# A change to a kernel

A Trainium2 kernel in raw Bass. Each change is traced through the code before it is run; then its result is given, and at the end why.

## The inputs

From the reference program:

~~~python
D_MODEL = 1024
BATCH = 1
SEQ = 256
DEPTH = 2
N_RET_HEADS = 4
RET_HEAD_DIM = 128
RET_WIDTH = N_RET_HEADS * RET_HEAD_DIM
POOL_WINDOWS = (2, 4, 8, 16)
POOL_GROUP_DIM = 128
POOL_WIDTH = len(POOL_WINDOWS) * POOL_GROUP_DIM
MIX_WIDTH = RET_WIDTH + POOL_WIDTH
IN_WIDTH = 4 * RET_WIDTH + POOL_WIDTH
CHUNK = 128
ROPE_BASE = 10000.0
CONV_WIDTH = 31
D_FF = -(-8 * D_MODEL // (3 * 256)) * 256
EPS = 1e-6
N_EVEN = (DEPTH + 1) // 2
N_ODD = DEPTH // 2
N_MIXERS = 2
CONV_WIDTH_2 = 3
HEAD_DIM = 64
N_Q_HEADS = D_MODEL // HEAD_DIM
N_KV_HEADS = 4
GROUP = N_Q_HEADS // N_KV_HEADS
WINDOW = 128
BLOCK = 128
D_FF_2 = ((8 * D_MODEL // 3 + 255) // 256) * 256
QKV_WIDTH = (N_Q_HEADS + 2 * N_KV_HEADS) * HEAD_DIM
N_CONV_LAYERS = (DEPTH + 1) // 2
N_ATTN_LAYERS = DEPTH // 2
_drawn_inputs = setup_inputs
def setup_inputs(seed=0):
    out = dict(first_inputs(seed))
    for name, value in second_inputs(seed + 1).items():
        if name != "x":
            out[name + "_2"] = value
    return out
def setup_inputs(seed=0):
    import zlib
    import numpy as np
    out = dict(_drawn_inputs(seed))
    spreads = {}
    factors = {'conv_b_pw1': 7.315,
     'conv_b_dw': 3.604,
     'conv_ln_b': 7.818,
     'conv_b_pw2': 4.713,
     'attn_q_gain_2': 5.508,
     'attn_k_gain_2': 7.588,
     'attn_sinks_2': 74.83}
    for name, (base, spread) in spreads.items():
        noise = np.random.default_rng([zlib.crc32(name.encode()), seed]).standard_normal(out[name].shape)
        drawn = base * np.exp(spread * noise) if base else spread * noise
        out[name] = __import__('jax').numpy.asarray(drawn.astype(out[name].dtype))
    for name, factor in factors.items():
        out[name] = (out[name] * factor).astype(out[name].dtype)
    return out
~~~

## The kernel

This version passes the check below. Parts that the changes do not touch are left out, as marked.

~~~python
from contextlib import ExitStack
import numpy as np
import concourse.bass as bass
from concourse import mybir
F32 = mybir.dt.float32
F32R = mybir.dt.float32r
I32 = mybir.dt.int32
ALU = mybir.AluOpType
ACT = mybir.ActivationFunctionType
AX = mybir.AxisListType
P = 128
D = 1024
T = 256
KD = D // P
FF = 2816
KF = FF // P
EPS = 1e-6
PIECE = 1024
# ... lines 19 to 44 stand in the diff
P2 = float(np.float32(np.round((TWO_PI - P1) * 2.0**17) / 2.0**17))
P3 = float(np.float32(np.round((TWO_PI - P1 - P2) * 2.0**27) / 2.0**27))
P4 = float(np.float32(TWO_PI - P1 - P2 - P3))
MAGIC = 1.5 * 2.0**23
HALF_PI = float(np.float32(np.pi / 2))
PI_IN = 3.1415925
G_QK, G_V, G_U, G_G, G_MO = 0, 64, 96, 128, 160
G_F0, G_PW1, G_PW2, G_F1 = 224, 752, 880, 944
G_CI, G_CO, G_F2 = 1472, 1664, 1728
G_Q0, G_KV, G_Q1, G_WO, G_F3 = 2256, 2288, 2320, 2352, 2416
TILES = 2944
PIECES = TILES // 8
G_FFN = (G_F0, G_F1, G_F2, G_F3)
UP_TILES = 16 * KF
def _marks():
    at = set(range(7, TILES, 8))
# ... lines 61 to 67 left out
def upto(g):
    assert g in MARKS
    return int(MARKED[g])
def stretch(ap, axis, n):
    shape = list(ap.shape)
    shape.insert(axis, n)
    return ap.unsqueeze(axis).broadcast_to(shape)
def halves(ap):
    return ap.rearrange("p (a b) -> p a b", a=2)
# ... lines 77 to 84 left out
ADD_AT = tally((i, 14 if i == 4 else 7) for i in range(8))
# ... lines 86 to 94 left out
    return KD * i + k + 1
def f_done(s, n):
    return FH_AT[s] + n + 1
UP_BANKS = (0, 1, 6, 2)
PAIRS = (0, 6, 4)
DOWN_BANKS = (3, 7, 6)
OUT_BANKS = (2, 3, 4, 5)
# ... lines 102 to 108 stand in the diff
        order += [("w", p, 0), ("w", p, 1)]
        if p < 6:
            order += [("s", p + 2, 0), ("s", p + 2, 1)]
        order.append(("v", p, 0))
        if p in (1, 2):
            order.append(("t", p + 1, 0))
    free = (0, 1, 6, 7)
    at = {key: free[n % 4] for n, key in enumerate(order)}
    before = {key: order[n - 4] if n >= 4 else None for n, key in enumerate(order)}
    return at, before
ATT_BANK, ATT_BEFORE = att_banks()
class Own:
    def __init__(self, sem):
        self.sem, self.n = sem, 0
    def mark(self, instruction):
# ... lines 124 to 130 stand in the diff
            return ctx.enter_context(nc.sbuf_tensor(name, shape, dt))
        def sem(name):
            return ctx.enter_context(nc.semaphore(name))
        raw_t = sb("raw_t", [P, RAW, CHUNK])
        hi_t = sb("hi_t", [P, RING, PIECE], F32R)
        lo_t = sb("lo_t", [P, RING, PIECE], F32R)
        h = sb("h", [P, KD, T])
        x2 = sb("x2", [P, KD, 2, T], F32R)
        f2 = sb("f2", [P, KF, 2, T], F32R)
        xh, xl, fh, fl = x2[:, :, 0, :], x2[:, :, 1, :], f2[:, :, 0, :], f2[:, :, 1, :]
        cst = sb("cst", [P, NCONST])
        col = sb("col", [P, NCOL])
        row = sb("row", [P, NROW])
        pw = sb("pw", [P, 4, P])
        one = sb("one", [P, P])
        mh = sb("mh", [P, 32])
        rbc = sb("rbc", [P, T])
        rb2 = sb("rb2", [P, T])
        ssum = sb("ssum", [P, T])
        sq = sb("sq", [P, 2, T])
        dg4 = sb("dg", [P, 4, P])
        st = sb("st", [P, 6, 2])
        ssum2 = sb("ssum2", [P, T])
        gg = sb("gg", [P, KD])
        scr = sb("scr", [P, SCR])
        banks = ctx.enter_context(nc.psum_tensor("banks", [P, 8, 512], F32))
        ident = cst[:, C_ID:C_ID + P]
        s_first, s_raw = sem("first"), [sem(f"raw{i}") for i in range(RAW)]
        s_x0, s_x1, s_cst, s_col0, s_col = sem("x0"), sem("x1"), sem("cst"), sem("col0"), sem("col")
        s_row, s_pw, s_pos, s_out = sem("row"), sem("pw"), sem("pos"), sem("out")
        s_hi, s_lo, s_tiles = sem("hi"), sem("lo"), sem("tiles")
        s_h, s_xh, s_xl, s_sq, s_ssum = sem("h"), sem("xh"), sem("xl"), sem("sq"), sem("ssum")
        s_one, s_mh, s_gg = sem("one"), sem("mh"), sem("gg")
        s_col_sums, s_mean, s_pow = sem("col_sums"), sem("mean"), sem("pow")
        s_dg, s_spread, s_rbc = sem("dg"), sem("spread"), sem("rbc")
        s_fh, s_fl = sem("fh"), sem("fl")
        dv, pl = Own(sem("dve_own")), Own(sem("pool_own"))
        def colv(name, i):
            return col[:, COLS[name] + i:COLS[name] + i + 1]
        def scratch(off, n):
            return scr[:, off:off + n]
# ... lines 172 to 180 left out
        def sync_program(e):
            e.dma_start(h[:, 0:2, :], xT[:, 0:2, :]).then_inc(s_x0, 16)
            e.dma_start(raw_t[:, 0, 0:PIECE], w[0, :, 0:PIECE]).then_inc(s_first, 16)
            e.dma_start(h[:, 2:8, :], xT[:, 2:8, :]).then_inc(s_x1, 16)
            e.dma_start(raw_t[:, 0, PIECE:CHUNK], w[0, :, PIECE:CHUNK]).then_inc(s_raw[0], 16)
            e.dma_start(col[:, FIRST_COLS:NCOL], cols[:, FIRST_COLS:NCOL]).then_inc(s_col, 16)
            load_chunk(e, 1)
            e.dma_start(cst[:, :], consts).then_inc(s_cst, 16)
            load_chunk(e, 2)
            e.dma_start(pw[:, :, :], poolw).then_inc(s_pw, 16)
# ... lines 191 to 196 stand in the diff
            e.wait_ge(s_out, 16 * KD)
        def raw_of(p):
            return raw_t[:, p // 2 % RAW, (p % 2) * PIECE:(p % 2 + 1) * PIECE]
        def arrived(e, p):
            if p == 0:
                e.wait_ge(s_first, 16)
            else:
                e.wait_ge(s_raw[p // 2 % RAW], 16 * (p // 2 // RAW + 1))
        def split_hi(e, p):
            arrived(e, p)
            if p >= RING:
                e.wait_ge(s_tiles, upto(8 * (p - RING) + 7))
            e.activation(hi_t[:, p % RING, :], raw_of(p), ACT.Copy).then_inc(s_hi, 1)
        def split_lo(e, p):
            if p >= RING:
                e.wait_ge(s_tiles, upto(8 * (p - RING) + 7))
            e.wait_ge(s_hi, p + 1)
            e.tensor_tensor(lo_t[:, p % RING, :], raw_of(p), hi_t[:, p % RING, :].bitcast(F32),
                            ALU.subtract).then_inc(s_lo, 1)
        hi_next, lo_next = [RING - 1], [RING - 1]
        def hi_to(e, c):
            while hi_next[0] < PIECES and 8 * (hi_next[0] - 4) + 3 <= c:
                split_hi(e, hi_next[0])
                hi_next[0] += 1
        def lo_to(e, c):
            while lo_next[0] < PIECES and 8 * (lo_next[0] - 3) + 3 <= c:
                split_lo(e, lo_next[0])
                lo_next[0] += 1
        def act_xh(e, i, k):
            if i:
                e.wait_ge(s_h, h_done(i, k))
            e.activation(xh[:, k, :], h[:, k, :], ACT.Copy, scale=gain(i, k)).then_inc(s_xh, 1)
        def dve_xl(e, i, k):
            e.wait_ge(s_xh, x_done(i, k))
            e.scalar_tensor_tensor(xl[:, k, :], h[:, k, :], gain(i, k), xh[:, k, :].bitcast(F32), ALU.mult,
                                   ALU.subtract).then_inc(s_xl, 1)
        def act_square(e, i, k):
            two = i == 4
            for n, (dst, by) in enumerate(((ssum, {}), (ssum2, {"scale": colv("fin_g", k)}))[:1 + two]):
                if k == 0:
                    if i and n == 0:
                        e.wait_ge(s_col_sums, i)
                    e.activation(dst[:, :], h[:, 0, :], ACT.Square, **by).then_inc(s_sq, 1)
                else:
                    add = ADD_AT[i] + (k - 1) * (1 + two) + n
                    if add >= 2:
                        e.wait_ge(s_ssum, add - 1)
                    e.activation(sq[:, add % 2, :], h[:, k, :], ACT.Square, **by).then_inc(s_sq, 1)
        def dve_square(e, i, k):
# ... lines 246 to 248 left out
            for n, dst in enumerate((ssum, ssum2)[:1 + two]):
                add = ADD_AT[i] + (k - 1) * (1 + two) + n
                if add > ADD_AT[i] + n:
                    e.wait_ge(s_ssum, add - two)
                e.wait_ge(s_sq, SQ_AT[i] + k * (1 + two) + n + 1)
                e.tensor_tensor(dst[:, :], dst[:, :], sq[:, add % 2, :], ALU.add).then_inc(s_ssum, 1)
# ... lines 255 to 259 left out
        def tile(e, g, dst, k, parts, first, last, arrives=None):
            slot, r = piece(e, g)
            c = slice(r * P, (r + 1) * P)
            if r == 0:
                e.wait_ge(s_hi, g // 8 + 1)
            if arrives:
                e.wait_ge(*arrives[0])
            e.matmul(dst, hi_t[:, slot, c], parts[:, k, 0, :], start=first, stop=False, skip_group_check=True)
            if arrives:
                e.wait_ge(*arrives[1])
            e.matmul(dst, hi_t[:, slot, c], parts[:, k, 1, :], start=False, stop=False, skip_group_check=True)
            if r == 0:
                e.wait_ge(s_lo, g // 8 + 1)
            m = e.matmul(dst, lo_t[:, slot, c], parts[:, k, 0, :], start=False, stop=last, skip_group_check=True)
            if g in MARKS:
                m.then_inc(s_tiles, 1)
        def broad_run(e, g, to, ks, parts, last_k, arrives=None):
# ... lines 277 to 287 stand in the diff
                e.wait_ge(s_lo, at)
            for j in range(n):
                slot, r = piece(e, g + j)
                m = e.matmul(banks[:, to[j], 0:T], lo_t[:, slot, r * P:(r + 1) * P], parts[:, ks[j], 0, :],
                             start=False, stop=ks[j] == last_k, skip_group_check=True)
                assert j == n - 1 or g + j not in MARKS
            if g + n - 1 in MARKS:
                m.then_inc(s_tiles, 1)
        def strip(e, g, dsts, k, first, last, arrives=None):
            slot, r = piece(e, g)
            c = slice(r * P, (r + 4) * P)
            for i in range(2):
# ... lines 300 to 302 left out
                if arrives and i == 0:
                    e.wait_ge(*arrives[0])
                e.matmul(dsts[i], xh[:, k, t], hi_t[:, slot, c], start=first, stop=False, skip_group_check=True)
                if arrives and i == 0:
                    e.wait_ge(*arrives[1])
# ... lines 308 to 311 left out
            if g + 3 in MARKS:
                m.then_inc(s_tiles, 1)
        def x_of(i, k):
            return (s_xh, x_done(i, k)), (s_xl, x_done(i, k))
        def f_of(s, n):
            return (s_fh, f_done(s, n)), (s_fl, f_done(s, n))
        def plain(e, dst, lhs, rhs, start=True, stop=True):
            return e.matmul(dst, lhs, rhs, start=start, stop=stop, skip_group_check=True)
        def pe_col_sums(e, i):
            ps = banks[:, rms_bank(i), :]
            e.wait_ge(s_ssum, squares_in(i))
            for n, sums in enumerate((ssum, ssum2)[:2 if i == 4 else 1]):
                for a in range(2):
                    m = plain(e, ps[:, 2 * n + a:2 * n + a + 1], sums[:, a * P:(a + 1) * P], one[:, 0:1])
            m.then_inc(s_col_sums, 1)
# ... lines 327 to 332 left out
        def pool_pow(e, i):
            e.wait_ge(s_mean, i + 1)
            e.tensor_tensor(st[:, 1, :], st[:, 0, :], mh[:, 0:2], ALU.pow).then_inc(s_pow, 1)
        def dve_dg(e, i):
            e.wait_ge(s_pow, i + 1)
            for n in range(4 if i == 4 else 2):
                src = st[:, 3 if i == 4 and n < 2 else 1, n % 2:n % 2 + 1]
                e.tensor_scalar(dg4[:, n, :], ident, src, None, ALU.mult).then_inc(s_dg, 1)
        def pe_spread(e, i):
            n = 4 if i == 4 else 2
            e.wait_ge(s_dg, DG_AT[i] + n)
            plain(e, banks[:, rms_bank(i), 0:n * P], one[:, :],
                  dg4[:, 0:n, :].rearrange("p a b -> p (a b)")).then_inc(s_spread, 1)
        def dve_rbc(e, i):
            e.wait_ge(s_spread, RBC_AT[i] + 1)
            e.tensor_copy(rbc[:, :], banks[:, rms_bank(i), 0:T]).then_inc(s_rbc, 1)
# ... lines 349 to 351 left out
        s_ring = [scratch(1536 + n * T, T) for n in range(2)]
        m_ring = [scratch(2048 + n * T, T) for n in range(2)]
        b_ring = [scratch(2560 + n * 512, 512) for n in range(2)]
        def pair_of(u, half):
            return banks[:, PAIRS[u % 3]:PAIRS[u % 3] + 2, half * T:(half + 1) * T]
        def pe_ffn(e, f):
# ... lines 358 to 364 stand in the diff
                for t in range(2):
                    if u == 2 and t == 0:
                        pe_col_sums(e, i)
                    broad_run(e, g0 + 16 * u + 8 * t, [PAIRS[u % 3] + t] * KD, range(KD), x2, KD - 1)
                    if u == 2 and t == 1:
                        pe_spread(e, i)
            for n in range(KD):
                if n >= 3:
                    e.wait_ge(s_h, h_done(i + 1, n - 3))
                bank, k = DOWN_BANKS[n % 3], 0
# ... lines 375 to 383 stand in the diff
            def gate(u):
                e.wait_ge(s_silu, KF * f + u + 1)
                e.tensor_tensor(m_ring[u % 2], s_ring[u % 2], t_ring[u % 3][:, T:2 * T], ALU.mult).then_inc(s_gated, 1)
            def low(u):
                e.wait_ge(s_fh, f_done(s, u))
                e.tensor_tensor(fl[:, u, :], m_ring[u % 2], fh[:, u, :].bitcast(F32), ALU.subtract).then_inc(s_fl, 1)
            def add(u):
                e.wait_ge(s_side, KF * f + u + 1)
                e.tensor_tensor(halves(t_ring[u % 3]), pair_of(u, 0), halves(b_ring[u % 2]), ALU.add).then_inc(s_up, 1)
# ... lines 393 to 399 left out
            for u in range(KF):
# ... lines 401 to 404 left out
                both = halves(t_ring[u % 3])
                e.wait_ge(s_up, KF * f + u + 1)
                e.tensor_tensor(both, both, stretch(rbc[:, :], 1, 2), ALU.mult).then_inc(s_scaled, 1)
# ... lines 408 to 415 left out
            for n in range(KD):
                c = g0 + UP_TILES + KF * (n + 1)
                lo_to(e, c)
                e.wait_ge(s_tiles, upto(c - 1))
# ... lines 420 to 422 left out
                e.tensor_tensor(h[:, n, :], ps[:, T:2 * T], h[:, n, :], ALU.add).then_inc(s_h, 1)
# ... lines 424 to 430 left out
        def act_ffn(e, f):
            i, g0, s = 2 * f + 1, G_FFN[f], 2 * f + 1
            def high(u):
                e.wait_ge(s_gated, KF * f + u + 1)
                e.activation(fh[:, u, :], m_ring[u % 2], ACT.Copy).then_inc(s_fh, 1)
            def side(u):
                e.wait_ge(s_tiles, upto(g0 + 16 * max(u, 1) + 15))
                if u >= 2:
                    e.wait_ge(s_up, KF * f + u - 1)
                e.activation(halves(b_ring[u % 2]), pair_of(u, 1), ACT.Copy).then_inc(s_side, 1)
# ... lines 441 to 470 left out
        def pe_out_block(e, s, g0, n_outer, order, j, n):
            dst = banks[:, OUT_BANKS[j // 2], (j % 2) * T:(j % 2 + 1) * T]
# ... lines 473 to 481 left out
        def dve_out(e, s, g0, n_outer, bias=None):
# ... lines 483 to 487 left out
            for pair in range(4):
# ... lines 489 to 492 left out
                if bias is None:
                    both = h[:, 2 * pair:2 * pair + 2, :]
# ... lines 495 to 664 left out
        def act_retention(e):
# ... lines 666 to 682 left out
            for half in range(2):
                e.wait_ge(s_pp, half + 1)
                for a in range(2):
                    gi = 2 * half + a
                    e.activation(fh[:, 4 + gi, :], banks[:, 6 + half, a * T:(a + 1) * T], ACT.Copy,
                                 scale=colv("pool_s", gi)).then_inc(s_fh, 1)
# ... lines 689 to 696 left out
        def dve_retention(e):
# ... lines 698 to 744 left out
            for pr in range(2):
                e.wait_ge(s_pv, pr + 1)
                e.tensor_copy(oT[:, 2 * pr:2 * pr + 2, :], halves(banks[:, pr, :])).then_inc(s_oT, 1)
            for half in range(2):
                e.wait_ge(s_fh, f_done(0, 2 * half + 1))
                for a in range(2):
                    gi = 2 * half + a
                    e.scalar_tensor_tensor(fl[:, 4 + gi, :], banks[:, 6 + half, a * T:(a + 1) * T], colv("pool_s", gi),
                                           fh[:, 4 + gi, :].bitcast(F32), ALU.mult, ALU.subtract).then_inc(s_fl, 1)
            for pr in range(2):
                lo_to(e, G_MO + 4 + 8 * pr)
                e.wait_ge(s_mu, pr + 1)
                both = oT[:, 2 * pr:2 * pr + 2, :]
                e.scalar_tensor_tensor(both, halves(banks[:, pr, :]), -1.0 / P, both, ALU.mult, ALU.add).then_inc(s_d, 1)
            lo_to(e, G_MO + 20)
            e.wait_ge(s_var, 1)
            e.tensor_scalar(gst[:, 0:8], banks[:, 6, 0:8], 1.0 / P, EPS, ALU.mult, ALU.add).then_inc(s_gmean, 1)
# ... lines 762 to 767 left out
            def low(hd):
                e.wait_ge(s_fh, f_done(0, 4 + hd))
                e.tensor_tensor(fl[:, hd, :], oT[:, hd, :], fh[:, hd, :].bitcast(F32), ALU.subtract).then_inc(s_fl, 1)
            for pr in range(2):
                e.wait_ge(s_gsp, pr + 1)
                e.wait_ge(s_osq, pr + 1)
                both = oT[:, 2 * pr:2 * pr + 2, :]
# ... lines 775 to 783 left out
        def pool_retention(e):
# ... lines 785 to 787 left out
            at = 0
            e.wait_ge(s_cst, 16)
            for gi in range(4):
                e.wait_ge(s_u, gi // 2 + 1)
                cur = up[:, gi, :]
                for s in range(gi + 1):
                    sh = 1 << s
                    low = 2 * sh - 1
                    dst = wide[at % 2]
                    if read[at % 2]:
                        e.wait_ge(s_y, read[at % 2])
                    e.wait_ge(pl.sem, pl.n)
                    pl.mark(e.tensor_tensor(dst[:, low:UPW], cur[:, low:UPW], cur[:, low - sh:UPW - sh], ALU.add))
                    read[at % 2] = 0
                    cur = dst
                    at += 1
                e.wait_ge(pl.sem, pl.n)
                e.tensor_tensor(cur[:, 16:32], cur[:, 16:32], cst[:, C_COR + 16 * gi:C_COR + 16 * gi + 16],
                                ALU.mult).then_inc(s_win, 1)
# ... lines 807 to 973 stand in the diff
        US = 8 + T
        su_r = [scratch(n * US, US) for n in range(2)]
        S0 = 2 * US
        sb_r = [scratch(S0 + n * T, T) for n in range(2)]
        sc_r = [scratch(S0 + 2 * T + n * T, T) for n in range(2)]
        sy_r = [scratch(S0 + 4 * T + n * T, T) for n in range(2)]
# ... lines 980 to 1001 left out
        def pe_short_spread(e):
            e.wait_ge(s_dg, DG_AT[4] + 4)
            plain(e, banks[:, RMS_BANK, :], one[:, :], dg4[:, :, :].rearrange("p a b -> p (a b)")).then_inc(s_spread, 1)
        def short_c(u):
            return G_CI + max(24 * (u // 2) + (16, 24)[u % 2], 48)
        def act_short(e):
            for u in range(16):
                j = u // 2
                hi_to(e, short_c(u))
                if u % 2 == 0:
# ... lines 1012 to 1014 left out
                    e.activation(sy_r[j % 2], su_r[j % 2][:, 6:6 + T], ACT.Copy, scale=colv("w_c3", j)).then_inc(s_stap, 1)
                else:
                    hi_to(e, short_c(u) + 3)
                    e.wait_ge(s_sgate, j + 1)
                    e.activation(fh[:, j, :], sc_r[j % 2], ACT.Copy).then_inc(s_fh, 1)
        def dve_short(e):
# ... lines 1021 to 1028 left out
            e.tensor_tensor(rb2[:, :], rbc[:, :], rbc[:, :], ALU.mult).then_inc(s_rbc, 1)
            e.wait_ge(s_rbc, RBC_AT[4] + 1)
            for u in range(16):
# ... lines 1032 to 1036 left out
                if u % 2 == 0:
# ... lines 1038 to 1043 left out
                    y, ub = sy_r[j % 2], su_r[j % 2]
                    e.wait_ge(s_stap, j + 1)
                    n = dv.mark(e.scalar_tensor_tensor(y, ub[:, 7:7 + T], colv("w_c3", 8 + j), y, ALU.mult, ALU.add))
                    e.wait_ge(dv.sem, n)
                    e.scalar_tensor_tensor(y, ub[:, 8:8 + T], colv("w_c3", 16 + j), y, ALU.mult, ALU.add).then_inc(s_sy, 1)
# ... lines 1049 to 1113 left out
        def pe_project(e, g0, dst, i, middle=None):
# ... lines 1115 to 1208 left out
        def act_attention(e):
            def q_square(c, a):
                src = qn[:, a, c * 512:(c + 1) * 512]
# ... lines 1212 to 1226 left out
            for half in range(2):
                e.wait_ge(s_tk, half + 1)
                e.activation(kT[:, 2 * half:2 * half + 2, :], halves(banks[:, 5 + half, :]), ACT.Copy,
                             scale=colv("k_g", 0)).then_inc(s_kT, 1)
# ... lines 1231 to 1256 left out
        def dve_attention(e):
# ... lines 1258 to 1266 left out
            def q_normed(c, a):
                src, r = heads(qn[:, a, c * 512:(c + 1) * 512]), r2[:, 16 * a:16 * a + 16]
# ... lines 1269 to 1435 left out
def kernel(**inputs):
# ... lines 1437 to 1469 left out
    parts += [flat(mixed(tiles(c_in[:, 0:1024]), tiles(c_in[:, 2048:3072]), tiles(c_in[:, 1024:2048]))),
              outer(a["conv_w_out_2"][0], range(8), N_SHORT)]
    parts += ffn(gu2[0][:, 0:2816], gu2[0][:, 2816:], a["ffn_w_down_2"][0])
    parts += [flat(strips(qkv[:, 0:512])), flat(strips(qkv[:, 1024:1536])), flat(strips(qkv[:, 512:1024])), outer(a["attn_w_o_2"][0], range(8), N_ATT)]
    parts += ffn(gu2[1][:, 0:2816], gu2[1][:, 2816:], a["ffn_w_down_2"][1])
    w = _np.concatenate(parts, axis=1)
# ... lines 1476 to 1487 stand in the diff
    rows = _np.ascontiguousarray(_np.broadcast_to(a["attn_sinks_2"], (128, NROW)))
    pos = _np.ascontiguousarray(_np.broadcast_to(a["positions"].reshape(1, 256), (128, 256)))
    xT = _np.ascontiguousarray(a["x"][0].T.reshape(8, 128, 256).transpose(1, 0, 2))
    poolw = _np.ascontiguousarray(a["pool_w"][0].transpose(1, 0, 2))
    c = _np.zeros((128, NCONST), _np.float32)
    c[:, C_ID:C_ID + 128] = _np.eye(128)
    i = _np.arange(128)[:, None]
    j = _np.arange(256)[None, :]
    for hd in range(4):
        lg = _np.log1p(-(2.0 ** (-5.0 - hd)))
        c[:, C_DEC + 256 * hd:C_DEC + 256 * hd + 256] = _np.where(
            j >= i, _np.exp(lg * _np.maximum(j - i, 0)), 0.0) * 128.0 ** -0.5
    dist = i + 128 - j
    far = _np.where((dist >= 0) & (dist < 128), -dist, -1e33)
    c[:, C_NEG:C_NEG + 384] = _np.concatenate([far[:, 128:256], far], axis=1)
# ... lines 1503 to 1514 stand in the diff
~~~

## The check

Each version is built for the chip and then run in the instruction-level simulator with its race detector on. The run must end, and the outputs must be finite and agree with the reference within bounds. A version can fail by a data race, a semaphore race, a deadlock, NaN or inf, wrong values, a read of memory that it has not written, or a refusal by the build. The simulator fills memory that was never written with NaN and refuses most reads of bytes that still belong to an earlier tile. The race detector takes semaphore waits and drains, with what follows from them, as order. Queue order serves between TensorE's matmuls and transposes, except in the row-tile case below; on another engine it does not order a compute instruction's write after an earlier compute instruction's read, whatever the distance. It also counts as data races, when nothing orders them, two engines on one PSUM bank and 32-partition quadrant, reads included; two matmuls from different row tiles of one tiling mode into one bank and quadrant; and two Pool instructions in which different Q7 cores both read or both write the same 16 partitions, the cores being counted from each operand's start partition. A wait on an engine's compute instruction covers its earlier compute instructions. Most reads of SBUF or PSUM bytes last written under another tensor's name are refused, padding included.

## Change 1, to the kernel above

~~~diff
--- before.py
+++ after.py
@@ -19,26 +19,24 @@
 CHUNK = 2 * PIECE
 RAW = 3
 RING = 6
-SCR = 12032
-TAPS = (13, 13, 13, 13, 13, 13, 16, 18)
+SCR = 12288
 WIDE = 2
 WARM_START = 14
 N_RET = 5
 N_CONF = 4
 N_SHORT = 4
 N_ATT = 6
-DIAGS = 24
 COLS = {}
 _at = 0
 for _name, _n in (("mix_g", 16), ("inv", 1), ("sgn", 1), ("ffn_g", 16), ("fin_g", 8), ("ret_g", 4), ("pool_s", 4), ("b_pw1", 16),
-                  ("w_dw", 31 * 8), ("b_dw", 8), ("ln_g", 8), ("ln_b", 8), ("b_pw2", 8), ("w_c3", 24),
+                  ("w_dw", 256), ("b_dw", 8), ("ln_g", 8), ("ln_b", 8), ("b_pw2", 8), ("w_c3", 24),
                   ("mix2_g", 16), ("ffn2_g", 16), ("q_g", 1), ("k_g", 1)):
     COLS[_name] = _at
     _at += _n
 NCOL = _at
 FIRST_COLS = 18
-C_ID, C_DEC, C_NEG, C_COR = 0, 128, 128 + 1024, 1536
-NCONST = 1600
+C_ID, C_DEC, C_NEG, C_COR, C_MASK = 0, 128, 128 + 1024, 1536, 1600
+NCONST = 1632
 NROW = 16
 TWO_PI = 2.0 * np.pi
 P1 = 6.28125
@@ -102,7 +100,7 @@
 SHORT_BANKS = (0, 1, 6, 2, 3, 4)
 RMS_BANK = 7
 def rms_bank(i):
-    return 2 if i % 2 else RMS_BANK
+    return 2 if i % 2 or i == 2 else RMS_BANK
 def att_banks():
     order = []
     for p in range(8):
@@ -124,7 +122,7 @@
         instruction.then_inc(self.sem, 1)
         self.n += 1
         return self.n
-def model_kernel(nc, w, poolw, xT, pos, cols, rows, consts, out):
+def model_kernel(nc, w, poolw, xT, pos, cols, rows, consts, shifts, out):
     ctx = ExitStack()
     with ctx:
         def sb(name, shape, dt=F32):
@@ -191,6 +189,8 @@
             e.dma_start(row[:, :], rows).then_inc(s_row, 16)
             for c in range(RAW, w.shape[0]):
                 load_chunk(e, c)
+                if 0 <= c - G_PW1 // 16 - 5 < KD:
+                    load_stack(e, c - G_PW1 // 16 - 5)
             for n in range(KD):
                 e.wait_ge(s_h, h_done(8, n))
                 e.dma_start(out[:, n, :], h[:, n, :]).then_inc(s_out, 16)
@@ -277,11 +277,11 @@
             n, at = len(to), g // 8 + 1
             if g % 8 == 0:
                 e.wait_ge(s_hi, at)
-            if arrives:
-                e.wait_ge(*arrives[0])
-                e.wait_ge(*arrives[1])
             for j in range(n):
                 slot, r = piece(e, g + j)
+                if arrives and (j == 0 or ks[j] != ks[j - 1]):
+                    e.wait_ge(*arrives(ks[j])[0])
+                    e.wait_ge(*arrives(ks[j])[1])
                 e.matmul(halves(banks[:, to[j], :]), hi_t[:, slot, r * P:(r + 1) * P], parts[:, ks[j], :, :],
                          start=ks[j] == 0, stop=False, skip_group_check=True)
             if g % 8 == 0:
@@ -358,7 +358,7 @@
             i, g0, s = 2 * f + 1, G_FFN[f], 2 * f + 1
             for k in range(KD):
                 both = [PAIRS[v] + t for v in range(WIDE) for t in range(2)]
-                broad_run(e, g0 + 4 * k, both, [k] * 4, x2, KD - 1, x_of(i, k))
+                broad_run(e, g0 + 4 * k, both, [k] * 4, x2, KD - 1, lambda k: x_of(i, k))
             for u in range(WIDE, KF):
                 if u >= len(PAIRS):
                     e.wait_ge(s_up, KF * f + u - len(PAIRS) + 1)
@@ -375,9 +375,8 @@
                 while k < KF:
                     g = g0 + UP_TILES + KF * n + k
                     to = min(KF, k + 8 - g % 8)
-                    if n == 0 and to == KF:
-                        to = max(k, KF - 2) if k < KF - 2 else k + 1
-                    broad_run(e, g, [bank] * (to - k), range(k, to), f2, KF - 1, f_of(s, to - 1) if n == 0 else None)
+                    broad_run(e, g, [bank] * (to - k), range(k, to), f2, KF - 1,
+                              (lambda k: f_of(s, k)) if n == 0 else None)
                     k = to
         def dve_ffn(e, f):
             i, g0, s = 2 * f + 1, G_FFN[f], 2 * f + 1
@@ -807,167 +806,259 @@
                 read[(at - 1) % 2] = gi + 1
             e.wait_ge(s_gmean, 1)
             e.tensor_tensor(gst[:, 8:16], gst[:, 0:8], mh[:, 0:8], ALU.pow).then_inc(s_gpow, 1)
-        UC = 32 + T
-        u_r = [scratch(n * UC, UC) for n in range(3)]
-        C0 = 3 * UC
+        US_C, NU = 288, 3
+        u_r = [scratch(n * US_C, US_C) for n in range(NU)]
+        C0 = NU * US_C
         ct_r = [scratch(C0 + n * 512, 512) for n in range(2)]
         cs_r = [scratch(C0 + 1024 + n * T, T) for n in range(2)]
         C1 = C0 + 1024 + 2 * T
         dw = scratch(C1, 8 * T).rearrange("p (a b) -> p a b", a=8)
         C2 = C1 + 8 * T
-        acc2 = [scratch(C2 + n * T, T) for n in range(2)]
-        C3 = C2 + 2 * T
-        dsq = scratch(C3, 8 * T).rearrange("p (a b) -> p a b", a=8)
-        C4 = C3 + 8 * T
-        dgr = [scratch(C4 + n * P, P) for n in range(DIAGS)]
-        assert C4 + DIAGS * P <= SCR
-        TAP_BANKS, MU_BANK, VAR_BANK = (3, 4), 5, 6
-        DIAG_AT = [sum(TAPS[:u]) for u in range(KD + 1)]
-        s_cpad, s_cup, s_sig, s_cu, s_diag, s_tap = sem("cpad"), sem("cup"), sem("sig"), sem("cu"), sem("diag"), sem("tap")
-        s_dw, s_cmu, s_cen, s_csq, s_cfold, s_cvar = sem("dw"), sem("cmu"), sem("cen"), sem("csq"), sem("cfold"), sem("cvar")
+        NQ = 4
+        dsq = scratch(C2, NQ * T).rearrange("p (a b) -> p a b", a=NQ)
+        sum_q = scratch(C2 + NQ * T, T)
+        C3 = C2 + (NQ + 1) * T
+        NS = 3
+        stack = [scratch(C3 + n * 4 * US_C, 4 * US_C) for n in range(NS)]
+        C4 = C3 + NS * 4 * US_C
+        diags = [scratch(C4 + n * PIECE, PIECE).rearrange("p (a b c) -> p a b c", a=4, b=8) for n in range(NS)]
+        assert C4 + NS * PIECE <= SCR
+        cb = pw[:, :, :].rearrange("p a b -> p (a b)")
+        shift, sum_d = ssum2[:, :], rb2[:, :]
+        mask = cst[:, C_MASK:C_MASK + 32]
+        CPAIRS = (0, 6, 4)
+        CONV_BANKS, STAT_BANK, NORM_BANKS = (3, 2), 6, (7, 0)
+        s_cpad, s_cside, s_cup, s_cscaled, s_sig = sem("cpad"), sem("cside"), sem("cup"), sem("cscaled"), sem("sig")
+        s_cu, s_diag, s_conv, s_dw = sem("cu"), sem("diag"), sem("conv"), sem("dw")
+        s_stack = [sem(f"stack{n}") for n in range(NS)]
+        s_cpart, s_shift, s_csq, s_sums, s_cstat = sem("cpart"), sem("shift"), sem("csq"), sem("sums"), sem("cstat")
         s_cmean, s_cpow, s_cdg, s_csp, s_cn, s_cz = sem("cmean"), sem("cpow"), sem("cdg"), sem("csp"), sem("cn"), sem("cz")
+        s_cen, s_run, s_kept = sem("cen"), sem("run"), sem("kept")
+        def c_pair(u, half):
+            return banks[:, CPAIRS[u % 3]:CPAIRS[u % 3] + 2, half * T:(half + 1) * T]
+        def load_stack(e, u):
+            e.wait_ge(s_cu, u + 1)
+            by_row = bass.AP(shifts, u * 32 * 4 * US_C, [[US_C, 4], [4 * US_C, 32], [1, US_C]])
+            e.dma_start(by_row, u_r[u % NU]).then_inc(s_kept, 16)
+            if u >= NS:
+                e.wait_ge(s_conv, u - NS + 1)
+            e.wait_ge(s_kept, 16 * (u + 1))
+            again = bass.AP(shifts, u * 32 * 4 * US_C, [[1, 4], [4 * US_C, 32], [1, 4 * US_C - 3]])
+            e.dma_start(stack[u % NS][:, 0:4 * US_C - 3], again).then_inc(s_stack[u % NS], 16)
         def pe_conformer(e):
             for u in range(KD):
-                if u >= len(UP_BANKS):
-                    e.wait_ge(s_cup, u - len(UP_BANKS) + 1)
+                if u >= len(CPAIRS):
+                    e.wait_ge(s_cup, u - len(CPAIRS) + 1)
+                if u == 1:
+                    pe_col_sums(e, 2)
+                if u == 2:
+                    pe_spread(e, 2)
                 for t in range(2):
-                    for k in range(KD):
-                        c = 16 * u + 8 * t + k
-                        if c == 10:
-                            pe_col_sums(e, 2)
-                        if c == 20:
-                            pe_spread(e, 2)
-                        tile(e, G_PW1 + c, banks[:, UP_BANKS[u % 4], t * T:(t + 1) * T], k, x2, k == 0, k == KD - 1,
-                             x_of(2, k) if c < KD else None)
-                if u >= 2:
-                    pe_conv_mean(e, u - 2)
-                if u >= 1:
-                    pe_taps(e, u - 1)
-            pe_conv_mean(e, 6)
-            pe_taps(e, 7)
-            pe_conv_mean(e, 7)
-            ps = banks[:, VAR_BANK, :]
-            for j in range(4):
-                e.wait_ge(s_csq, j // 2 + 1)
-                for a in range(2):
-                    plain(e, ps[:, a:a + 1], dsq[:, j, a * P:(a + 1) * P], one[:, 0:1], j == 0 and a == 0, False)
-            e.wait_ge(s_cfold, 1)
-            for a in range(2):
-                m = plain(e, ps[:, a:a + 1], dsq[:, 4, a * P:(a + 1) * P], one[:, 0:1], False, True)
-            m.then_inc(s_cvar, 1)
-            e.wait_ge(s_cdg, 2)
-            plain(e, banks[:, RMS_BANK, 0:T], one[:, :], dg4[:, 0:2, :].rearrange("p a b -> p (a b)")).then_inc(s_csp, 1)
+                    broad_run(e, G_PW1 + 16 * u + 8 * t, [CPAIRS[u % 3] + t] * KD, range(KD), x2, KD - 1,
+                              (lambda k: x_of(2, k)) if u == 0 and t == 0 else None)
+                if u == 3:
+                    pe_conv(e, 0)
+                    pe_conv(e, 1)
+                if u == 5:
+                    e.wait_ge(s_dw, 2)
+                    plain(e, banks[:, CONV_BANKS[1], 0:T], one[:, :], dw[:, 0, :], True, False)
+                    plain(e, banks[:, CONV_BANKS[1], 0:T], one[:, :], dw[:, 1, :], False, True).then_inc(s_cpart, 1)
+                    pe_conv(e, 2)
+                    e.wait_ge(s_shift, 1)
+                    pe_conv(e, 3)
+            for u in range(4, KD):
+                pe_conv(e, u)
+            ps = banks[:, STAT_BANK, :]
+            e.wait_ge(s_sums, 2)
+            pe_stat(e, ps[:, 0:2], sum_d, True, False)
+            pe_stat(e, ps[:, 2:4], sum_q, False, False)
+            e.wait_ge(s_dw, KD)
+            pe_stat(e, ps[:, 0:2], dw[:, 7, :], False, True)
+            e.wait_ge(s_csq, 7)
+            pe_stat(e, ps[:, 2:4], dsq[:, 7 % NQ, :], False, True).then_inc(s_cstat, 1)
+            for n in range(2):
+                e.wait_ge(s_cdg, n + 1)
+                plain(e, banks[:, NORM_BANKS[n], 0:T], one[:, :],
+                      dg4[:, 2 * n:2 * n + 2, :].rearrange("p a b -> p (a b)")).then_inc(s_csp, 1)
             pe_out_blocks(e, 2, G_PW2, N_CONF, range(KD), 0, 8 * N_CONF)
             pe_out_rest(e, 2, G_PW2, N_CONF, range(KD))
-        def pe_taps(e, u):
+        def pe_stat(e, dst, src, start, stop):
+            for a in range(2):
+                m = plain(e, dst[:, a:a + 1], src[:, a * P:(a + 1) * P], one[:, 0:1], start and a == 0, stop)
+            return m
+        def pe_conv(e, u):
+            e.wait_ge(s_diag, u + 1)
+            e.wait_ge(s_stack[u % NS], 16 * (u // NS + 1))
             if u >= 2:
                 e.wait_ge(s_dw, u - 1)
-            e.wait_ge(s_cu, u + 1)
-            ub, ps = u_r[u % 3], banks[:, TAP_BANKS[u % 2], :]
-            for k in range(TAPS[u]):
-                e.wait_ge(s_diag, DIAG_AT[u] + k + 1)
-                plain(e, ps[:, 0:T], dgr[(DIAG_AT[u] + k) % DIAGS], ub[:, 2 + k:2 + k + T], k == 0,
-                      k == TAPS[u] - 1).then_inc(s_tap, 1)
-        def pe_conv_mean(e, u):
-            e.wait_ge(s_dw, u + 1)
-            m = plain(e, banks[:, MU_BANK, 0:T], one[:, :], dw[:, u, :], u == 0, u == KD - 1)
-            if u == KD - 1:
-                m.then_inc(s_cmu, 1)
+            for m in range(8):
+                for g in range(4):
+                    out_g = banks[32 * g:32 * g + 32, CONV_BANKS[u % 2], 0:T]
+                    last = plain(e, out_g, diags[u % NS][:, g, m, :], stack[u % NS][:, g * US_C + 4 * m:g * US_C + 4 * m + T], m == 0, m == 7)
+            last.then_inc(s_conv, 1)
         def act_conformer(e):
+            def squares(first, n):
+                if first == 0:
+                    e.wait_ge(s_cen, 1)
+                else:
+                    e.wait_ge(s_dw, first + 1)
+                if first >= NQ:
+                    e.wait_ge(s_run, 2 * max(1, first - NQ))
+                e.activation(dsq[:, first % NQ:first % NQ + n, :], dw[:, first:first + n, :], ACT.Square).then_inc(s_csq, 1)
             for u in range(KD):
-                c = G_PW1 + max(16 * (u + 1), 20)
+                c = G_PW1 + 16 * (u + 1)
                 hi_to(e, c)
-                e.wait_ge(s_cup, u + 1)
+                e.wait_ge(s_tiles, upto(c - 1))
+                if u:
+                    e.wait_ge(s_cup, u)
+                e.activation(halves(cb), c_pair(u, 1), ACT.Copy).then_inc(s_cside, 1)
+                hi_to(e, c + 3)
+                for v in ((), (0, 1))[u == 1] if u < 2 else (u,):
+                    e.wait_ge(s_cscaled, v + 1)
+                    if v >= 2:
+                        e.wait_ge(s_cu, v - 1)
+                    e.activation(cs_r[v % 2], ct_r[v % 2][:, T:2 * T], ACT.Sigmoid,
+                                 bias=colv("b_pw1", 8 + v)).then_inc(s_sig, 1)
+                if u == 5:
+                    hi_to(e, c + 11)
+                    squares(0, 2)
+                    squares(2, 1)
+                    squares(3, 1)
+            hi_to(e, G_PW2)
+            for u in range(4, KD):
+                squares(u, 1)
+            e.activation(cs_r[0][:, 0:1], cs_r[0][:, 0:1], ACT.Silu)
+            e.wait_ge(s_cstat, 1)
+            for j in range(KD):
+                if j == 4:
+                    hi_to(e, G_PW2 + 20)
+                e.wait_ge(s_cn, j + 1)
+                if j >= NQ:
+                    e.wait_ge(s_fl, f_done(2, j - NQ))
+                e.activation(dsq[:, j % NQ, :], dw[:, j, :], ACT.Silu, scale=colv("ln_g", j),
+                             bias=colv("ln_b", j)).then_inc(s_cz, 1)
+                e.wait_ge(s_cz, j + 1)
+                e.activation(fh[:, j, :], dsq[:, j % NQ, :], ACT.Copy).then_inc(s_fh, 1)
+        def dve_conformer(e):
+            def add(u):
+                e.wait_ge(s_cside, u + 1)
                 if u >= 2:
                     e.wait_ge(s_cu, u - 1)
-                e.activation(cs_r[u % 2], ct_r[u % 2][:, T:2 * T], ACT.Sigmoid, bias=colv("b_pw1", 8 + u)).then_inc(s_sig, 1)
-                for k in range(TAPS[u]):
-                    n = DIAG_AT[u] + k
-                    if n >= DIAGS:
-                        e.wait_ge(s_tap, n - DIAGS + 1)
-                    e.activation(dgr[n % DIAGS], ident, ACT.Copy, scale=colv("w_dw", 8 * k + u)).then_inc(s_diag, 1)
-            hi_to(e, G_PW2)
-            for a in range(4):
-                e.wait_ge(s_cen, a + 1)
-                e.activation(dsq[:, 2 * a:2 * a + 2, :], dw[:, 2 * a:2 * a + 2, :], ACT.Square).then_inc(s_csq, 1)
-            e.wait_ge(s_cvar, 1)
-            for a in range(4):
-                if a == 2:
-                    hi_to(e, G_PW2 + 20)
-                for j in (2 * a, 2 * a + 1):
-                    e.wait_ge(s_cn, a + 1)
-                    e.activation(dsq[:, j, :], dw[:, j, :], ACT.Silu, scale=colv("ln_g", j),
-                                 bias=colv("ln_b", j)).then_inc(s_cz, 1)
-                    e.wait_ge(s_cz, j + 1)
-                    e.activation(fh[:, j, :], dsq[:, j, :], ACT.Copy).then_inc(s_fh, 1)
-        def dve_conformer(e):
-            lo_to(e, G_PW1 + 10)
+                e.tensor_tensor(halves(ct_r[u % 2]), c_pair(u, 0), halves(cb), ALU.add).then_inc(s_cup, 1)
+            def scale(u):
+                both = halves(ct_r[u % 2])
+                e.wait_ge(s_cup, u + 1)
+                e.tensor_tensor(both, both, stretch(rbc[:, :], 1, 2), ALU.mult).then_inc(s_cscaled, 1)
+            def glu(u):
+                e.wait_ge(s_cpad, 1)
+                e.wait_ge(s_sig, u + 1)
+                e.wait_ge(s_cscaled, u + 1)
+                if u >= NU:
+                    e.wait_ge(s_kept, 16 * (u - NU + 1))
+                e.scalar_tensor_tensor(u_r[u % NU][:, 30:30 + T], ct_r[u % 2][:, 0:T], colv("b_pw1", u), cs_r[u % 2],
+                                       ALU.add, ALU.mult).then_inc(s_cu, 1)
+            def diagonals(u):
+                if u >= NS:
+                    e.wait_ge(s_conv, u - NS + 1)
+                by_tap = col[:, COLS["w_dw"] + 32 * u:COLS["w_dw"] + 32 * u + 32]
+                e.tensor_tensor(diags[u % NS].rearrange("p a b c -> p (a b) c"), stretch(mask, 1, 32), stretch(by_tap, 2, 32),
+                                ALU.mult).then_inc(s_diag, 1)
+            def take(u):
+                ps = banks[:, CONV_BANKS[u % 2], 0:T]
+                e.wait_ge(s_conv, u + 1)
+                if u < 2:
+                    e.tensor_scalar(dw[:, u, :], ps, colv("b_dw", u), None, ALU.add).then_inc(s_dw, 1)
+                else:
+                    e.scalar_tensor_tensor(dw[:, u, :], ps, colv("b_dw", u), shift, ALU.add, ALU.subtract).then_inc(s_dw, 1)
+            def gather(u, at, last=False):
+                e.wait_ge(s_dw, u + 1)
+                n = [e.tensor_tensor(sum_d, sum_d, dw[:, u, :], ALU.add)]
+                e.wait_ge(s_csq, at)
+                n.append(e.tensor_tensor(sum_q, sum_q, dsq[:, u % NQ, :], ALU.add))
+                for m in n:
+                    m.then_inc(s_sums if last else s_run, 1)
+            lo_to(e, G_PW1 + 16)
             dve_mean(e, 2)
+            add(0)
             dve_dg(e, 2)
-            lo_to(e, G_PW1 + 20)
+            diagonals(0)
+            lo_to(e, G_PW1 + 32)
+            add(1)
             dve_rbc(e, 2)
-            for u in range(KD):
-                c = G_PW1 + max(16 * (u + 1), 20)
+            scale(0)
+            scale(1)
+            diagonals(1)
+            glu(0)
+            glu(1)
+            for u in range(2, KD):
+                c = G_PW1 + 16 * (u + 1)
                 lo_to(e, c)
-                e.wait_ge(s_tiles, upto(G_PW1 + 16 * u + 15))
-                e.tensor_tensor(halves(ct_r[u % 2]), halves(banks[:, UP_BANKS[u % 4], :]), stretch(rbc[:, :], 1, 2),
-                                ALU.mult).then_inc(s_cup, 1)
-                if u >= 1:
-                    dve_chains(e, u - 1)
-                e.wait_ge(s_sig, u + 1)
-                if u == 0:
-                    e.wait_ge(s_cpad, 3)
-                if u >= 3:
-                    e.wait_ge(s_tap, DIAG_AT[u - 2])
-                e.scalar_tensor_tensor(u_r[u % 3][:, 32:UC], ct_r[u % 2][:, 0:T], colv("b_pw1", u), cs_r[u % 2], ALU.add,
-                                       ALU.mult).then_inc(s_cu, 1)
+                add(u)
+                scale(u)
+                lo_to(e, c + 3)
+                glu(u)
+                if u not in (5, 7):
+                    diagonals(u)
+                if u == 3:
+                    take(0)
+                    take(1)
+                if u == 5:
+                    e.wait_ge(s_cpart, 1)
+                    e.tensor_scalar(shift, banks[:, CONV_BANKS[1], 0:T], 1.0 / (2 * P), None, ALU.mult).then_inc(s_shift, 1)
+                    e.wait_ge(s_shift, 1)
+                    e.tensor_tensor(dw[:, 0:2, :], dw[:, 0:2, :], stretch(shift, 1, 2), ALU.subtract).then_inc(s_cen, 1)
+                    lo_to(e, c + 11)
+                    e.wait_ge(s_cen, 1)
+                    e.tensor_tensor(sum_d, dw[:, 0, :], dw[:, 1, :], ALU.add).then_inc(s_run, 1)
+                    e.wait_ge(s_csq, 1)
+                    e.tensor_tensor(sum_q, dsq[:, 0, :], dsq[:, 1, :], ALU.add).then_inc(s_run, 1)
+                    take(2)
+                    diagonals(5)
+                    take(3)
+                    for v in (2, 3):
+                        e.wait_ge(s_run, 2 * (v - 1))
+                        gather(v, v)
             lo_to(e, G_PW2)
-            dve_chains(e, KD - 1)
-            e.wait_ge(s_cmu, 1)
-            for a in range(4):
-                both = dw[:, 2 * a:2 * a + 2, :]
-                e.scalar_tensor_tensor(both, stretch(banks[:, MU_BANK, 0:T], 1, 2), -1.0 / D, both, ALU.mult,
-                                       ALU.add).then_inc(s_cen, 1)
-            e.wait_ge(s_csq, 4)
-            n = dv.mark(e.tensor_tensor(dsq[:, 4:6, :], dsq[:, 4:6, :], dsq[:, 6:8, :], ALU.add))
+            for u in range(4, KD - 1):
+                take(u)
+                if u == 4:
+                    diagonals(7)
+                e.wait_ge(s_run, 2 * (u - 1))
+                gather(u, u, u == KD - 2)
+            take(KD - 1)
+            ps = banks[:, STAT_BANK, :]
+            e.wait_ge(s_cstat, 1)
+            n = dv.mark(e.tensor_scalar(st[:, 2:4, :], ps[:, 0:4].rearrange("p (a b) -> p a b", a=2), 1.0 / D, None, ALU.mult))
             e.wait_ge(dv.sem, n)
-            e.tensor_tensor(dsq[:, 4, :], dsq[:, 4, :], dsq[:, 5, :], ALU.add).then_inc(s_cfold, 1)
-            e.wait_ge(s_cvar, 1)
-            e.tensor_scalar(st[:, 0, :], banks[:, VAR_BANK, 0:2], 1.0 / D, EPS, ALU.mult, ALU.add).then_inc(s_cmean, 1)
+            n = dv.mark(e.tensor_tensor(st[:, 4, :], st[:, 2, :], st[:, 2, :], ALU.mult))
+            e.wait_ge(dv.sem, n)
+            e.scalar_tensor_tensor(st[:, 0, :], st[:, 3, :], EPS, st[:, 4, :], ALU.add, ALU.subtract).then_inc(s_cmean, 1)
             e.wait_ge(s_cpow, 1)
-            for n in range(2):
-                e.tensor_scalar(dg4[:, n, :], ident, st[:, 1, n:n + 1], None, ALU.mult).then_inc(s_cdg, 1)
-            e.wait_ge(s_csp, 1)
-            for a in range(4):
-                both = dw[:, 2 * a:2 * a + 2, :]
-                e.tensor_tensor(both, stretch(banks[:, RMS_BANK, 0:T], 1, 2), both, ALU.mult).then_inc(s_cn, 1)
-                if a == 2:
+            n = dv.mark(e.tensor_tensor(st[:, 5, :], st[:, 2, :], st[:, 1, :], ALU.mult))
+            for a in range(2):
+                m = e.tensor_scalar(dg4[:, a, :], ident, st[:, 1, a:a + 1], None, ALU.mult)
+            m.then_inc(s_cdg, 1)
+            e.wait_ge(dv.sem, n)
+            for a in range(2):
+                m = e.tensor_scalar(dg4[:, 2 + a, :], ident, st[:, 5, a:a + 1], None, ALU.mult)
+            m.then_inc(s_cdg, 1)
+            for j in range(KD):
+                if j == 4:
                     lo_to(e, G_PW2 + 20)
-                for j in (2 * a, 2 * a + 1):
-                    e.wait_ge(s_fh, f_done(2, j))
-                    e.tensor_tensor(fl[:, j, :], dsq[:, j, :], fh[:, j, :].bitcast(F32), ALU.subtract).then_inc(s_fl, 1)
-        def dve_chains(e, u):
-            ub = u_r[u % 3]
-            acc, last = [dw[:, u, :], acc2[u % 2]], [0, 0]
-            e.wait_ge(s_cu, u + 1)
-            for n, k in enumerate(range(TAPS[u], 31)):
-                src, wk = ub[:, 2 + k:2 + k + T], colv("w_dw", 8 * k + u)
-                if n == 0:
-                    last[0] = dv.mark(e.tensor_scalar(acc[0], src, wk, colv("b_dw", u), ALU.mult, ALU.add))
-                elif n == 1:
-                    last[1] = dv.mark(e.tensor_scalar(acc[1], src, wk, None, ALU.mult))
-                else:
-                    e.wait_ge(dv.sem, last[n % 2])
-                    last[n % 2] = dv.mark(e.scalar_tensor_tensor(acc[n % 2], src, wk, acc[n % 2], ALU.mult, ALU.add))
-            e.wait_ge(dv.sem, max(last))
-            n = dv.mark(e.tensor_tensor(acc[0], acc[0], acc[1], ALU.add))
-            e.wait_ge(dv.sem, n)
-            e.wait_ge(s_tap, DIAG_AT[u + 1])
-            e.tensor_tensor(dw[:, u, :], banks[:, TAP_BANKS[u % 2], 0:T], dw[:, u, :], ALU.add).then_inc(s_dw, 1)
+                e.wait_ge(s_csp, 1)
+                n = dv.mark(e.tensor_tensor(dw[:, j, :], banks[:, NORM_BANKS[0], 0:T], dw[:, j, :], ALU.mult))
+                e.wait_ge(s_csp, 2)
+                e.wait_ge(dv.sem, n)
+                e.tensor_tensor(dw[:, j, :], dw[:, j, :], banks[:, NORM_BANKS[1], 0:T], ALU.subtract).then_inc(s_cn, 1)
+                if j:
+                    low(e, j - 1)
+            low(e, KD - 1)
+        def low(e, j):
+            e.wait_ge(s_fh, f_done(2, j))
+            e.tensor_tensor(fl[:, j, :], dsq[:, j % NQ, :], fh[:, j, :].bitcast(F32), ALU.subtract).then_inc(s_fl, 1)
         def pool_conformer(e):
             e.wait_ge(s_fl, f_done(1, KF - 1))
-            for n in range(3):
-                e.memset(u_r[n][:, 0:32], 0.0).then_inc(s_cpad, 1)
+            e.memset(scr[:, 0:NU * US_C], 0.0).then_inc(s_cpad, 1)
             pool_pow(e, 2)
             e.wait_ge(s_cmean, 1)
             e.tensor_tensor(st[:, 1, :], st[:, 0, :], mh[:, 0:2], ALU.pow).then_inc(s_cpow, 1)
@@ -1476,12 +1567,14 @@
     w = _np.ascontiguousarray(w.reshape(128, -1, CHUNK).transpose(1, 0, 2))
     def column(v):
         return _np.asarray(v).reshape(-1, 128).T
+    taps = _np.concatenate([a["conv_w_dw"][0], _np.zeros((1, 1024), _np.float32)])
+    taps = taps.reshape(8, 4, 8, 4, 32).transpose(1, 4, 2, 3, 0).reshape(128, 256)
     f = _np.float32(10000.0) ** (-_np.arange(64, dtype=_np.float32) / _np.float32(64))
     inv = _np.concatenate([f, f])[:, None]
     sgn = _np.where(_np.arange(128) < 64, -1.0, 1.0).astype(_np.float32)[:, None]
     cols = _np.ascontiguousarray(_np.concatenate([
         column(a["mixer_norm_g"]), inv, sgn, column(a["ffn_norm_g"]), column(a["final_norm_g"]), column(a["ret_norm_g"]),
-        column(a["pool_scale"]), column(a["conv_b_pw1"]), column(a["conv_w_dw"][0]), column(a["conv_b_dw"]),
+        column(a["pool_scale"]), column(a["conv_b_pw1"]), taps, column(a["conv_b_dw"]),
         column(a["conv_ln_g"]), column(a["conv_ln_b"]), column(a["conv_b_pw2"]), column(a["conv_w_2"][0]),
         column(a["norm_mixer_2"]), column(a["norm_ffn_2"]),
         _np.tile(a["attn_q_gain_2"].T, (2, 1)), _np.tile(a["attn_k_gain_2"].T, (2, 1))], axis=1))
@@ -1503,12 +1596,14 @@
     for g in range(4):
         wnd = 2 << g
         c[:, C_COR + 16 * g:C_COR + 16 * g + 16] = wnd / _np.minimum(_np.arange(16) + 1, wnd)
+    c[:, C_MASK:C_MASK + 32] = _np.tile(_np.eye(32), (4, 1))
     nc = _bacc.Bacc("TRN2", target_bir_lowering=False, num_devices=1)
     arrays = {"w": w, "poolw": poolw, "xT": xT, "pos": pos, "cols": cols, "rows": rows, "consts": c}
     aps = [nc.dram_tensor(n, v.shape, _mybir.dt.from_np(v.dtype), kind="ExternalInput").ap()
            for n, v in arrays.items()]
     out = nc.dram_tensor("out", (128, 8, 256), _mybir.dt.float32, kind="ExternalOutput").ap()
-    model_kernel(nc, *aps, out)
+    shifts = nc.dram_tensor("shifts", (8, 32, 4, 288), _mybir.dt.float32, kind="Internal")
+    model_kernel(nc, *aps, shifts, out)
     r = _run(nc, [arrays], core_ids=[0])
     got = _np.asarray(r.results[0]["out"])
     return _np.ascontiguousarray(got.transpose(1, 0, 2).reshape(1024, 256).T)[None]
~~~

### Trace

1. Hunks in order.
- Constants: SCR 12032→12288; TAPS and DIAGS go; w_dw 248→256 columns; C_MASK=1600, NCONST 1632.
- rms_bank(2) moves from bank 7 to bank 2.
- model_kernel gains DRAM `shifts`.
- sync_program interleaves load_stack(0..7) after chunks 52..59.
- broad_run waits for each k; pe_ffn passes lambdas, and the n==0 tail split goes.
- The conformer is rewritten: wide runs on pairs 0/6/4, stacked convolution in banks 3/2, statistics in bank 6, norm in banks 7/0, scratch map and semaphores new, `pw`, `ssum2`, `rb2` reused.
- Host: taps, mask, shifts.

2. Space. Scratch: C0=864, C1=864+1024+512=2400, C2=4448, C3=4448+5·256=5728, C4=5728+3456=9184, end 12256 ≤ 12288. Printed SBUF bytes: raw/hi/lo 73728, h 8192, x2 16384, f2 45056, cst 6528, col 412·4=1648, row 64, pw 2048, one 512, mh 128, rbc/rb2/ssum/ssum2 4096, sq 2048, dg 2048, st 48, gg 32, scr 49152. The sum is 211712, against about 212,800 (about 208 KiB), so about 1,100 bytes remain. Any tensor in left-out lines 172-180 is not visible; the printed ones fit.

3. Is the shifted layout right? `by_row` steps [288,4],[1152,32],[1,288]: partition 32g+i lands at i·1152+g·288. `again` gives partition 32s+i the row i shifted by s, 1149 columns, last element 1148+3=1151, inside the row. Hence stack[32s+i, 288g+4m+t] = u[32g+i, 4m+s+t]. Highest column read is 864+28+255=1147, below 1149. Source columns 286 and 287 are zeros from `e.memset(scr[:, 0:NU * US_C], 0.0)`, which glu (30:286) never touches. Every byte read is written.

4. Weights. Host taps (m,s,u,g,i) transposed to (s,i,u,g,m) put w[4m+s] at column 32u+8g+m. The mask is δ(i,c) on each 32 rows. Product `diags[:, g, m, :]` is [128,32]; tap 31 is the zero row. Tap k reads u[t+k] with 30 leading zeros, the causal 31-tap form; before it was 32 zeros with offset 2+k, equal. Outputs start at 0/32/64/96, K=128, so only column tiles differ. `start` at m==0 clears one quadrant each, as the Trainium skill's PSUM page gives the zero region.

5. DMA order. load_stack(u) waits s_cu u+1, writes DRAM, waits s_kept 16(u+1), then reads back. The next kept DMA is issued only after that full count, so two never share it in flight. Slot reuse: `e.wait_ge(s_conv, u - NS + 1)`; glu(3) waits s_kept 16 before rewriting u_r[0]. s_stack[n] has one DMA per use, and the next follows s_conv. The DMA's 128-row operand meets a 4×32 one with equal counts; whether the builder compares shapes is not printed.

6. Could the sync queue block itself? Chunk 52+u replaces the slot of relative pieces 4+2u and 5+2u. DVE splits pieces ≤6 before glu(0); at u=2 it splits to 8, then 9. ACT at u=2 needs piece 10 (chunk 52), issued before stack 0's wait. At u=5, ACT hi_to(c+11) reaches 17, chunk 55, issued before stack 3. At u=7 ACT reaches 20, chunk 57, issued before stack 5. Stack 3 needs s_conv 1 (PE after u=3), stack 5 needs 3 (PE in u=5), stack 7 needs 5 (after the loop). None depends on a later chunk. load_chunk's own waits are left out.

7. Engine cycles. PE u=3 needs s_cup 1, then diag 1,2 and stacks 0,1; add(0), diagonals(0), diagonals(1), glu(0) and glu(1) come before DVE's u=2. DVE u=3: diagonals(3) waits s_conv 1, take(0), take(1) follow. PE u=5: s_dw 2, cpart, conv(2), s_shift, conv(3). DVE u=5: s_cpart, shift, cen, sums (csq 1), take(2), diagonals(5) (conv 3), take(3). ACT gives csq 1 after cen, 2 after s_dw 3, 3 after s_dw 4. At u=6 diagonals(6) waits conv 4. Tail: take(4), diagonals(7) (conv 5), gathers. No cycle appears.

8. Counts. s_run: 2 after the init, 4, 6, 8, 10 after gathers 2..5; waits 2(u−1) at u=2..6 are 2..10. gather(6) raises s_sums to 2. dsq reuse: squares 4 and 5 wait 2, 6 waits 4, 7 waits 6, each covering the slot's last reader. PE waits csq 7. Silu at j≥4 waits fl(j−4), which itself followed fh(j−4).

9. PSUM banks. c_pair(u,1) is read by ACT, then DVE reads the same banks only after s_cside. PE reuses a pair after s_cup u−2. Bank 2: col sums, spread, dve_rbc(2), then conv(1) after s_diag 2, which DVE issues after dve_rbc. Bank 2 next holds cpart after s_dw 2, and conv(3) after s_shift. Is bank 6 still read (pair 7) when statistics start? s_sums 2 comes after add(7), so no. Banks 7 and 0 last held pairs 7 and 6, both read. Output banks 2,3 follow s_dw 8. At entry, bank 7 is written at u=1, after x_of(2,7) covered the last down read.

10. Statistics. One start at sum_d a=0 clears the bank; other columns overwrite, then dw[7] and dsq[7] add. Shift is constant over channels, so mean and variance of the shifted data serve LayerNorm. st 2..5 steps carry dv waits, and dv.sem n is waited before st[:,5] is used. The norm is dw·rstd − mean·rstd, with one PSUM input per instruction.

11. Same-engine read after write. scale waits s_cup; centring waits s_shift, covering both takes; take(2) reads shift after that. rbc is read by scale(0) after dve_rbc with no printed s_rbc wait; the tail of dve_rbc (349-351) is left out, so this cannot be settled from the printed lines. The dummy Silu on cs_r[0] follows squares, whose s_dw waits lie after glu(7) and so cover sigmoid(6).

12. Reused names. cb is rewritten after s_cup; pool weights in pw were last read in retention. ssum2 and rb2 are otherwise written at norm 4. dw under FFN's b_ring is last read by ACT Silu, covered by s_cz 8.

13. broad_run. Merging 16..21 at n==0 delays the lo pass until f(21); the removed split held no printed mark, and f(21) waits on up tiles. x_of(2,7) needs only FFN 0. Conformer runs are eight tiles aligned to 8, marked at the last; other marks are in left-out lines.

14. Weighing: no fault found. The riskiest new access is the stack read-back from DRAM, closed by `e.wait_ge(s_kept, 16 * (u + 1))` and PE's s_stack wait. Left open are the rbc wait, DMA shape acceptance and the margin of about 1,100 bytes. The forecast is a pass.

Verdict before the run: it passes the check (chance of passing: 80 in 100).

### Result

The version passed the check. It also gave the right result on a Trainium2 chip.

## Why change 1 passed

A near version failed with a semaphore race:

~~~text
SemaphoreRace: SP (I-222) increments semaphore 169:stack from 16 to 32 and is not ordered after PE (I-8389)'s wait for it >= 16, which can be met by SP (I-215) (incremented it to 16) and also by this update: on hardware the wait may pass after either.
~~~

From that version to this one (the hunks that bear on the fault; 2 others are left out):

~~~diff
--- before.py
+++ after.py
@@ -828,7 +828,8 @@
         mask = cst[:, C_MASK:C_MASK + 32]
         CPAIRS = (0, 6, 4)
-        CONV_BANKS, STAT_BANK, NORM_BANK = (3, 2), 6, 7
+        CONV_BANKS, STAT_BANK, NORM_BANKS = (3, 2), 6, (7, 0)
         s_cpad, s_cside, s_cup, s_cscaled, s_sig = sem("cpad"), sem("cside"), sem("cup"), sem("cscaled"), sem("sig")
-        s_cu, s_stack, s_diag, s_conv, s_dw = sem("cu"), sem("stack"), sem("diag"), sem("conv"), sem("dw")
+        s_cu, s_diag, s_conv, s_dw = sem("cu"), sem("diag"), sem("conv"), sem("dw")
+        s_stack = [sem(f"stack{n}") for n in range(NS)]
         s_cpart, s_shift, s_csq, s_sums, s_cstat = sem("cpart"), sem("shift"), sem("csq"), sem("sums"), sem("cstat")
         s_cmean, s_cpow, s_cdg, s_csp, s_cn, s_cz = sem("cmean"), sem("cpow"), sem("cdg"), sem("csp"), sem("cn"), sem("cz")
@@ -844,5 +845,5 @@
             e.wait_ge(s_kept, 16 * (u + 1))
             again = bass.AP(shifts, u * 32 * 4 * US_C, [[1, 4], [4 * US_C, 32], [1, 4 * US_C - 3]])
-            e.dma_start(stack[u % NS][:, 0:4 * US_C - 3], again).then_inc(s_stack, 16)
+            e.dma_start(stack[u % NS][:, 0:4 * US_C - 3], again).then_inc(s_stack[u % NS], 16)
         def pe_conformer(e):
             for u in range(KD):
@@ -889,5 +889,5 @@
         def pe_conv(e, u):
             e.wait_ge(s_diag, u + 1)
-            e.wait_ge(s_stack, 16 * (u + 1))
+            e.wait_ge(s_stack[u % NS], 16 * (u // NS + 1))
             if u >= 2:
                 e.wait_ge(s_dw, u - 1)
~~~

The riskiest place is the read-back into `stack`, which PE awaits through a semaphore. The near version counted all eight read-backs on one `s_stack`. Its PE waited `16 * (u + 1)`, and SP issued the next read-back with no wait on `s_stack` for the earlier one's count or for PE to pass its wait on it; the `s_conv` wait begins only at u = 3 and covers only slot u - 3. The message shows this: SP's I-222 raises the count from 16 to 32, unordered with PE's wait for 16, which I-215 should meet. The DMA page of the Trainium skill warns that two DMAs in flight on one semaphore can fill each other's count.

Now `s_stack[u % NS]` gives one semaphore per slot. Its next increment, for u + 3, follows `e.wait_ge(s_conv, u - NS + 1)`, and `s_conv` is raised by matmuls after PE's own wait. `s_kept` stays single, but SP waits for its full count before the next DMA on it, so its increments are ordered with each other.

The same diff moves the second norm product from bank 7 to bank 0. Before, if both products shared bank 7 (the lines that used `NORM_BANK` are not printed), PE could write one part of it while DVE read another. The message does not report this, so that conflict is likely, not run.

The trace in hindsight. The forecast was right. Step 5 decided it: "s_stack[n] has one DMA per use, and the next follows s_conv", together with the full-count wait on `s_kept`. The scratch end 12256, the 211712-byte sum, chunks 52 to 59, and the `s_run` waits 2 to 10 recount correctly. Step 9 closes banks 7 and 0, though it does not say why two norm banks are needed. The result settles three open doubts: the DMA shapes are accepted, the SBUF margin suffices, and `rbc` is ordered enough for the check. Steps 2, 6, 11, 12 and 13 leaned partly on left-out lines (other tensors, `load_chunk`, the tail of `dve_rbc`, the pool weights' last read, the marks).

To carry over. When a change streams DMAs into a ring of slots, check that each semaphore's next DMA is ordered after the consumer's wait on the last one, or after the last one's full count.
